# A change to a kernel

A Trainium2 kernel in raw Bass. Each change is traced through the code before it is run; then its result is given, and at the end why.

## The inputs

From the reference program:

~~~python
D_MODEL = 1024
BATCH = 1
SEQ = 256
DEPTH = 1
N_MEM = 256
D_MIX = D_MODEL
HEAD_DIM = 64
NSA_HEADS = 8
NSA_KV_HEADS = 2
NSA_WIDTH = NSA_HEADS * HEAD_DIM
NSA_KV_WIDTH = NSA_KV_HEADS * HEAD_DIM
CONV_WIDTH = D_MIX - NSA_WIDTH
CONV_K = 3
CMP_LEN = 32
CMP_STRIDE = 16
CMP_HIDDEN = 256
SEL_LEN = 64
N_SEL = 16
WINDOW = 512
Q_BLK = 128
ROPE_THETA = 10000.0
XATTN_HEADS = 4
XATTN_HEAD_DIM = D_MODEL // XATTN_HEADS
N_EXPERTS = 32
TOP_K = 4
D_FF = D_MODEL
SWIGLU_LIMIT = 7.0
SWIGLU_ALPHA = 1.702
MOE_BLK = 128
RMS_EPS = 1e-5
NEG_INF = -1e30
FORCED = 1e30
IN_SIZES = (NSA_WIDTH, NSA_KV_WIDTH, NSA_KV_WIDTH, NSA_KV_WIDTH, NSA_KV_WIDTH, NSA_KV_WIDTH, NSA_KV_WIDTH, 3 * NSA_HEADS, CONV_WIDTH, CONV_WIDTH, CONV_WIDTH)
IN_COLS = NSA_WIDTH + 6 * NSA_KV_WIDTH + 3 * NSA_HEADS + 3 * CONV_WIDTH
kernel_name = 'hymba_nsa_shortconv_moe_block'
~~~

The reference program's inputs, by name, type and shape:

~~~text
x: float32 [1, 256, 1024]
mem: float32 [1, 256, 1024]
positions: int32 [1, 256]
g_mix_norm: float32 [1, 1024]
w_mix_in: float32 [1, 1024, 2840]
cmp_pos_k: float32 [1, 32, 64]
cmp_pos_v: float32 [1, 32, 64]
cmp_w1_k: float32 [1, 2048, 256]
cmp_b1_k: float32 [1, 256]
cmp_w2_k: float32 [1, 256, 64]
cmp_w1_v: float32 [1, 2048, 256]
cmp_b1_v: float32 [1, 256]
cmp_w2_v: float32 [1, 256, 64]
conv_w: float32 [1, 3, 512]
g_nsa_out: float32 [1, 512]
g_conv_out: float32 [1, 512]
w_mix_out: float32 [1, 1024, 1024]
g_xattn_norm: float32 [1, 1024]
g_mem_norm: float32 [1, 1024]
w_xq: float32 [1, 1024, 1024]
w_xkv: float32 [1, 1024, 2048]
w_xo: float32 [1, 1024, 1024]
g_moe_norm: float32 [1, 1024]
w_router: float32 [1, 1024, 32]
b_router: float32 [1, 32]
w_gate_up: float32 [1, 32, 1024, 2048]
b_gate_up: float32 [1, 32, 2048]
w_down: float32 [1, 32, 1024, 1024]
b_down: float32 [1, 32, 1024]
g_final: float32 [1024]
~~~

## The kernel

This version passes the check below. Parts that the changes do not touch are left out, as marked.

~~~python
import math
import numpy as np
import concourse.bass as bass
from concourse import mybir
from contextlib import ExitStack
F32 = mybir.dt.float32
F32R = mybir.dt.float32r
BF16 = mybir.dt.bfloat16
I32 = mybir.dt.int32
ALU = mybir.AluOpType
ACT = mybir.ActivationFunctionType
AX = mybir.AxisListType.X
P = 128
BANK = 512
D = 1024
S = 256
T = S // P
KC = D // P
HD = 64
# ... lines 20 to 26 left out
XH, XD = 4, 256
E = 32
FF = 1024
LIM, ALPHA = 7.0, 1.702
SLOTS = 64
ROUNDS = S // SLOTS
RING = 11
FILLS = 6
GU_FILLS = 4
# ... lines 36 to 45 left out
    def link(ins, sem=None):
        sem = default if sem is None else sem
        key = id(sem)
        count[key] = count.get(key, 0) + 1
        ins.then_inc(sem, 1)
        eng.wait_ge(sem, count[key])
    return link
def trunk(nc, x, mem, positions, g_mix_norm, w_mix_in, cmp_pos_k, cmp_pos_v, cmp_w1_k, cmp_b1_k,
# ... lines 54 to 57 left out
    with ctx:
# ... lines 59 to 75 left out
        H = sb("H", [P, T, D])
# ... lines 77 to 81 left out
        XS = XM[:, 0:2048].rearrange("p (t n) -> p t n", t=T)
# ... lines 83 to 85 left out
        MV = mem_raw
        xtf, mtf = XMT[:, 0:2048], XMT[:, 2048:4096]
        XT = xtf.rearrange("p (k n) -> p k n", k=KC)
        ROW_AT = [(R, R_p, kc * ROWC) for kc in range(6)] + [(R, R_p, 22528), (A, A_p, ROWB * ROWC)]
# ... lines 90 to 115 left out
        eps = sb("eps", [P, 1])
        ss = sb("ss", [P, 4])
        rst = sb("rst", [P, 4])
# ... lines 119 to 122 left out
        turn = early_sb([P, T, 32])
# ... lines 124 to 162 left out
        def raw(u):
            base, at = unit_raw(u)
            return base[:, at:at + BANK]
        def low(u):
            base, at = unit_raw(u)
            return (R_p if base is R else A_p)[:, at:at + BANK]
        def high(u):
            if u >= UNITS_O:
                return QK_p[:, u % KC * BANK:(u % KC + 1) * BANK]
            if u >= UNITS:
                at = (12288, 4096)[u // KC - 7] + u % KC * BANK
# ... lines 174 to 212 left out
        U_FIRST = 2
# ... lines 214 to 223 left out
        sq_junk = [QK[:, 2048 + t * D:2048 + (t + 1) * D] for t in range(T)]
        P2T = xtf.rearrange("p (t h m n) -> p t h m n", t=T, h=XH, m=2)
        R_slot = [R[:, f * 4096:(f + 1) * 4096] for f in range(6)]
        ring = [R_slot[0], R_slot[2], R_slot[1], R_slot[3], A[:, 0:4096], XM[:, :], R_slot[4], QK[:, :], R_slot[5], XMT[:, :],
                MK[:, MOE_KEEP:MOE_KEEP + 4096]]
        BW = 2 * FF + D
        BD = BW // 4
        b_raw = convT[:].rearrange("p c n -> p (c n)")[:, 0:BD]
        b_dense = XMT[:, 2048:2048 + 3 * BD // 2].bitcast(BF16).rearrange("p (k n) -> p k n", k=3)
# ... lines 233 to 239 stand in the diff
        early_junk = convT[:].rearrange("p c n -> p (c n)")
        cvf = convT[:].rearrange("p c n -> p (c n)")
        xgT = cvf[:, 0:512].rearrange("p (m n) -> p m n", m=KC)
        selT = cvf[:, 512:768]
        selx = cvf[:, 768:896].rearrange("p (t n) -> p t n", t=T)
        ROW = ROUNDS * E
        keys = mkf[:, 0:T * ROW].rearrange("p (t c) -> p t c", t=T)
# ... lines 247 to 252 stand in the diff
        rtf = A[:, 7680:8192]
        rank = rtf[:, 0:SLOTS]
        lg = rtf[:, 64:128].rearrange("p (t e) -> p t e", t=T)
        gt = rtf[:, 128:192].rearrange("p (t e) -> p t e", t=T)
        eq = rtf[:, 192:256].rearrange("p (t e) -> p t e", t=T)
        cum = rtf[:, 256:320].rearrange("p (t e) -> p t e", t=T)
        gex = rtf[:, 320:384].rearrange("p (t e) -> p t e", t=T)
# ... lines 260 to 271 left out
        gfin = late[:, 0:D]
# ... lines 273 to 276 left out
        ps = ctx.enter_context(nc.psum_tensor("ps", [P, 8 * BANK], F32))
        def bank(i, n=1):
            return ps[:, i * BANK:(i + n) * BANK]
        G_BANK, U_BANK, O_BANK, X_BANK, Y_BANK = 0, 1, 2, 3, 4
# ... lines 281 to 297 left out
        dve_seq, act_seq = sem("dve_seq"), sem("act_seq")
# ... lines 299 to 327 left out
        freed = sem("freed")
        m_selx, m_selg, m_bsel, m_gath, m_xg = sem("m_selx"), sem("m_selg"), sem("m_bsel"), sem("m_gath"), sem("m_xg")
        m_gcl, m_swi, m_sg, m_h = sem("m_gcl"), sem("m_swi"), sem("m_sg"), sem("m_h")
        m_tr, m_hT, m_sgT, m_sTc, m_bias, m_o = (sem("m_tr"), sem("m_hT"), sem("m_sgT"), sem("m_sTc"), sem("m_bias"),
                                                 sem("m_o"))
        m_y, m_xr, m_xT = sem("m_y"), sem("m_xr"), sem("m_xT")
# ... lines 334 to 337 left out
        f_go = sem("f_go")
        f_root = sem("f_root")
        f_out = sem("f_out")
# ... lines 341 to 353 left out
        A_EXP, B_EXP = E - 2, E - 1
# ... lines 355 to 371 left out
        GU_A, GU_B, DN_A = FILLS * A_EXP + GU_FILLS, FILLS * A_EXP + 2 * GU_FILLS, FILLS * A_EXP + 2 * GU_FILLS + FILLS - GU_FILLS
        def spare_slot(j):
            return 6 + j % SPARE
        with nc.Block() as block:
            @block.sync
            def _(sp):
                for t in range(T):
                    sp.dma_start(H[:, t, :], x_v[:, t, :]).then_inc(ld_x[t], 16)
                for kc in range(KC):
                    base, _, at = ROW_AT[kc]
                    sp.dma_start(base[:, at:at + ROWC], w_mix_in[0, kc * P:(kc + 1) * P, 0:ROWC]).then_inc(ld_row[ROW_GROUP[kc][0]], 16)
# ... lines 383 to 405 left out
                sp.dma_start(w_xv, chunked(w_xkv[0, :, D:2 * D])).then_inc(ld_xv, 16)
# ... lines 407 to 409 left out
                sp.dma_start(w_a, chunked(w_xkv[0, :, 0:D])).then_inc(ld_xk, 16)
# ... lines 411 to 415 left out
                sp.dma_start(w_out[:, J:J + CC, :], chunked(w_mix_out[0, NSA:D, :])).then_inc(ld_out, 16)
# ... lines 417 to 420 left out
                for n in range(2):
                    sp.dma_start(w_o2[:, n], chunked(w_xo[0, :, n * BANK:(n + 1) * BANK])).then_inc(ld_o2, 16)
# ... lines 423 to 429 left out
                def fill_half(n, h):
# ... lines 431 to 438 left out
                    dst = ring[slot][:, 2048 * h:2048 * (h + 1)].rearrange("p (c n) -> p c n", c=c.stop - c.start)
                    sp.dma_start(dst, src[:, c, :]).then_inc(arrived[slot], 16)
                for n, (k, j) in enumerate(STREAM):
                    if n == FILLS * G_EXP + 2:
                        sp.wait_ge(dve_flg, 1)
                        more = sp.value_load(flg[0:1, 1:2], min_val=0, max_val=1)
                        with sp.If(more > 0):
                            with sp.Fori(0, ROUNDS - 1) as r:
                                on = sp.value_load(flg[0:1, bass.ds(r + 1, 1)], min_val=0, max_val=1)
                                with sp.If(on > 0):
                                    with sp.Fori(0, E) as e:
                                        for i in range(FILLS):
                                            sp.wait_ge(g_freed, r * (E * FILLS) + e * FILLS + i + 1)
                                            fill(bass.ds(e, 1), i, spare_slot(i)).then_inc(g_arr[i % SPARE], 16)
                            sp.wait_ge(g_done, 1)
                    if n == 2:
                        sp.wait_ge(pe_two, TWO["q", 1])
                        sp.dma_start(b_raw[:, 0:BANK], b_gate_up[0].rearrange("e (q n) -> (e q) n", q=4)).then_inc(ld_bias, 16)
                        sp.dma_start(b_raw[:, BANK:BD], b_down[0].rearrange("e (q n) -> (e q) n", q=4)).then_inc(ld_bias, 16)
                    if n == 5:
# ... lines 459 to 461 left out
                        for part in range(3):
                            rows = b_prt[part * E:(part + 1) * E, :]
                            sp.dma_start(rows[:, 0:2 * FF].rearrange("e (q n) -> e q n", q=4), b_dense[:, part, 0:BANK]).then_inc(ld_bias, 16)
                            sp.dma_start(rows[:, 2 * FF:BW].rearrange("e (q n) -> e q n", q=4), b_dense[:, part, BANK:BD]).then_inc(ld_bias, 16)
# ... lines 466 to 470 left out
                        fill(slice(1, 2), 4, ring_slot(1, 4)).then_inc(arrived[ring_slot(1, 4)], 16)
# ... lines 472 to 479 left out
                    if n in (RING, RING + GU_FILLS):
                        sp.wait_ge(pe_xo, 5 if n == RING else 6)
                        fill_half(n, 0)
                        sp.wait_ge(freed, n - RING + 1)
# ... lines 484 to 486 left out
                    if n >= RING:
                        sp.wait_ge(freed, n - RING + 1)
                    if n == FILLS * E - 1:
                        f = (j - GU_FILLS) * 4 * P
                        halves = w_down[0, k:k + 1, f:f + 4 * P, :].rearrange("o (p h c) n -> p h (o c n)", h=2, c=2)
                        sp.dma_start(ring[ring_slot(k, j)][:, 0:2 * D], halves[:, 0]).then_inc(arrived[ring_slot(k, j)], 16)
                        sp.dma_start(ring[ring_slot(k, j)][:, 2 * D:4 * D], halves[:, 1]).then_inc(ld_last, 16)
                    else:
                        fill(slice(k, k + 1), j, ring_slot(k, j)).then_inc(arrived[ring_slot(k, j)], 16)
                sp.wait_ge(freed, FILLS * A_EXP + GU_FILLS + 2)
# ... lines 497 to 503 stand in the diff
            def _(pool):
                link = links(pool, pool_seq)
                link(nc.gpsimd.memset(ident[:], 0.0))
                nc.gpsimd.affine_select(out=ident[:], in_=ident[:], compare_op=ALU.not_equal, fill=1.0, base=0,
                                        pattern=[[-1, P]], channel_multiplier=1).then_inc(pool_cst, 1)
                nc.gpsimd.memset(ones[:], 1.0).then_inc(pool_cst, 1)
                link(nc.gpsimd.memset(mask[:], 0.0))
                nc.gpsimd.affine_select(out=mask[:], in_=mask[:], compare_op=ALU.is_ge, fill=NEG, base=P,
                                        pattern=[[-1, S]], channel_multiplier=1).then_inc(pool_cst, 1)
# ... lines 513 to 526 left out
                def fold_squares(x):
                    link(nc.gpsimd.tensor_tensor(x[:, :, 0:2, :], x[:, :, 0:2, :], x[:, :, 2:4, :], ALU.add))
                    nc.gpsimd.tensor_tensor(x[:, :, 0, :], x[:, :, 0, :], x[:, :, 1, :], ALU.add).then_inc(pool_mix, 1)
# ... lines 530 to 544 left out
                link(nc.gpsimd.iota(iot.rearrange("p (s n) -> p s n", s=2), pattern=[[0, 2], [1, SLOTS]], base=0,
                                    channel_multiplier=0, allow_small_or_imprecise_dtypes=True), pool_moe)
                for part in range(3):
                    link(nc.gpsimd.iota(bdiff[part * E:(part + 1) * E], pattern=[[0, SLOTS]], base=0, channel_multiplier=1,
# ... lines 549 to 560 left out
            def _(act):
# ... lines 562 to 568 left out
                def x_high(b):
# ... lines 570 to 572 left out
                    for a in range(2):
                        c = 2 * b + a
                        nc.scalar.activation(x_hi[:, c, :], bank(3 + 4 * (b % 2))[:, a * S:(a + 1) * S], ACT.Copy,
                                             scale=gmx[:, c:c + 1]).then_inc(act_xhi, 1)
                def row_high(kc):
# ... lines 578 to 580 left out
                    base, _, at = ROW_AT[kc]
# ... lines 582 to 584 left out
                def unit_high(u):
# ... lines 586 to 602 left out
                    if UNITS <= u < UNITS_O:
                        nc.scalar.activation(high(u), raw(u), ACT.Copy, scale=prm[:, R_XA + kc:R_XA + kc + 1]).then_inc(act_uhi, 1)
                    else:
                        nc.scalar.copy(high(u), raw(u)).then_inc(act_uhi, 1)
# ... lines 607 to 614 left out
                for t in range(T):
                    act.wait_ge(ld_x[t], 16)
                    root(t, H[:, t, :], early_junk).then_inc(act_sqrt, 1)
# ... lines 618 to 631 left out
                def rows_out(t):
                    pr = bank(4 * t, 3)
                    nc.scalar.copy(kraw[:, t], pr[:, NSA:NSA + 768].rearrange("p (k n) -> p k n", k=3)[:, :, 0:P]).then_inc(act_rows, 1)
                    nc.scalar.activation(vrow[:, t, :, :], pr[:, 640:1408].rearrange("p (k n) -> p k n", k=3)[:, :, 0:P],
                                         ACT.Copy, scale=rst[:, t:t + 1]).then_inc(act_rows, 1)
# ... lines 637 to 650 left out
                for t in range(T):
                    nc.scalar.activation(u_sb[:, t, :], bank(UNIT_BANKS[1][t]), ACT.Copy, scale=rst[:, t:t + 1]).then_inc(act_cb, 1)
                    unit_high(19 + t)
                def mem_high(b):
                    act.wait_ge(pe_xmT, 4 + b + 1)
                    for a in range(2):
                        c = 2 * b + a
                        nc.scalar.activation(m_hi[:, c, :], bank((0, 4, 2, 6)[b])[:, a * S:(a + 1) * S], ACT.Copy,
                                             scale=prm[:, R_MEM + c:R_MEM + c + 1]).then_inc(act_xhi, 1)
                def taps_first(i):
# ... lines 661 to 664 left out
                    nc.scalar.activation(conv_y[:, i, :], uT, ACT.Copy, scale=prm[:, R_CW + 8 + i:R_CW + 8 + i + 1]).then_inc(act_cy, 1)
# ... lines 666 to 679 left out
                for t in range(T):
                    nc.scalar.activation(b_sb[:, t, :], bank(UNIT_BANKS[2][t]), ACT.Copy, scale=rst[:, t:t + 1]).then_inc(act_cb, 1)
                act.wait_ge(pe_cT, 1)
                nc.scalar.copy(qT[:, 0:2, :].rearrange("p a n -> p (a n)"), bank(0)).then_inc(act_qkT, 1)
                nc.scalar.copy(qT[:, 2:4, :].rearrange("p a n -> p (a n)"), bank(4)).then_inc(act_qkT, 1)
                nc.scalar.copy(kT.rearrange("p a n -> p (a n)"), bank(2)).then_inc(act_qkT, 1)
# ... lines 686 to 690 left out
                for c in range(CC):
                    nc.scalar.activation(mix_hi[1][:, c, :], conv_y[:, c, :], ACT.Copy,
                                         scale=prm[:, R_CNV + c:R_CNV + c + 1]).then_inc(act_thi, 1)
                def kv_out(i):
                    q, t = i // T, i % T
                    act.wait_ge(pe_unit, (q + 4) * KC)
                    dst = MV if q < 2 else k_rows
                    nc.scalar.activation(dst[:, t, (q % 2) * BANK:(q % 2 + 1) * BANK], bank(UNIT_BANKS[3 + q][t]), ACT.Copy,
                                         scale=rst[:, 2 + t:3 + t]).then_inc(act_kv, 1)
                def exps(n):
# ... lines 701 to 703 left out
                    for g in range(G):
                        for k in range(2):
                            nc.scalar.activation(Pb[:, n % 2, g, k, 0:nk], Pb[:, n % 2, g, k, 0:nk], ACT.Exp,
                                                 bias=nmx[:, n % 2, 2 * g + k:2 * g + k + 1],
                                                 accum_out=smx[:, n % 2, 2 * g + k:2 * g + k + 1]).then_inc(act_e, 1)
# ... lines 709 to 717 left out
                def hidden_out():
                    act.wait_ge(pe_hid, 1)
                    nc.scalar.copy(hid, bank(3)[:, 0:CHID]).then_inc(act_hid, 1)
                def hidden_exp():
                    act.wait_ge(dve_hx, 1)
                    nc.scalar.activation(hy, hy, ACT.Exp, scale=-2.0 * 0.7978845608028654).then_inc(act_hs, 1)
# ... lines 724 to 726 left out
                def cmp_out():
                    act.wait_ge(pe_hid, 5)
                    nc.scalar.copy(PTc, bank(3)).then_inc(act_ce, 1)
                def weight_high(i):
# ... lines 731 to 736 left out
                    nc.scalar.copy(wo_hi[:, c, :], w_out[:, c, :]).then_inc(act_whi, 1)
                def o_high(t):
                    act.wait_ge(pe_pv, t + 1)
                    o = bank(7 if t == 0 else 3).rearrange("p (j n) -> p j n", j=J)
                    for j in range(J):
                        nc.scalar.activation(mix_hi[0][:, j, t * P:(t + 1) * P], o[:, j, :], ACT.Copy,
                                             scale=prm[:, R_NSA + j:R_NSA + j + 1]).then_inc(act_thi, 1)
# ... lines 744 to 776 left out
                nc.scalar.activation(gsr[:, 0:2], bank(3)[:, 0:2], ACT.Sqrt, bias=eps[:], scale=1.0 / CONVW).then_inc(act_sst, 1)
# ... lines 778 to 785 left out
                nc.scalar.activation(gsr[:, 2:4], bank(2)[:, 0:2], ACT.Sqrt, bias=eps[:], scale=1.0 / NSA).then_inc(act_sst, 1)
                def second(what, t, b, dst, scale=None):
                    act.wait_ge(pe_two, TWO[what, t])
                    nc.scalar.activation(dst, bank(b), ACT.Copy, scale=1.0 if scale is None else scale).then_inc(act_two, 1)
                def split_high(what, t, dst):
                    act.wait_ge(pe_two, TWO[what, t])
                    for h in range(2):
                        nc.scalar.copy(dst[:, 4 * h:4 * h + 4, :], bank(4 * t + h).rearrange("p (c n) -> p c n", c=4)).then_inc(act_sp, 1)
                def second_gain(what, t, row):
                    act.wait_ge(pe_two, TWO[what, t])
                    for c in range(4, KC):
                        ins = nc.scalar.activation(h2T[:, c, t * P:(t + 1) * P], bank(4 * t + 1)[:, (c - 4) * P:(c - 3) * P],
                                                   ACT.Copy, scale=prm[:, row + c:row + c + 1])
                    ins.then_inc(act_two, 1)
# ... lines 800 to 803 left out
                for t in range(T):
                    act.wait_ge(dve_h1, T + t + 1)
                    root(t, H[:, t, :], sq_junk[t]).then_inc(act_rt, 1)
# ... lines 807 to 815 left out
                def exps2(t):
                    act.wait_ge(dve_m2, t + 1)
                    act.wait_ge(pe_two, TWO["qT", t])
                    for h in range(XH):
                        nc.scalar.activation(P2[:, t, h, :], bank(4 * t + 2, 2)[:, h * S:(h + 1) * S], ACT.Exp,
                                             bias=cnm[:, XH * t + h:XH * t + h + 1], scale=XD ** -0.5,
                                             accum_out=csm[:, XH * t + h:XH * t + h + 1]).then_inc(act_e2, 1)
                second("qT", 1, 5, last_half(qT2, 1))
                def pv_second(t):
                    act.wait_ge(pe_two, TWO["pv", t])
                    act.wait_ge(dve_sum2, t + 1)
                    for h in (2, 3):
                        ins = nc.scalar.activation(XS[:, t, h * XD:(h + 1) * XD], bank(4 * t + 3)[:, (h - 2) * XD:(h - 1) * XD],
                                                   ACT.Copy, scale=csm[:, XH * t + h:XH * t + h + 1])
                    ins.then_inc(act_two, 1)
                act.wait_ge(ld_bias, 16 * 2)
                nc.scalar.copy(b_dense[:, 0, :], b_raw).then_inc(act_part, 1)
# ... lines 833 to 845 left out
                nc.scalar.copy(b_dense[:, 2, :], b_raw).then_inc(act_part, 1)
# ... lines 847 to 852 left out
                for t in range(T):
                    act.wait_ge(dve_h2, 3 + t)
                    root(t, H[:, t, :], h2_junk).then_inc(act_rt, 1)
                    if t == 0:
                        second_gain("h2T", t, R_MOE)
                for t in range(T):
                    act.wait_ge(dve_ng, t + 1)
                    nc.scalar.activation(gex[:, t, :], lg[:, t, :], ACT.Exp, bias=gneg[:, t:t + 1]).then_inc(act_gx, 1)
                act.wait_ge(m_gath, 1)
                nc.scalar.copy(hmf, bank(X_BANK)).then_inc(m_xr, 1)
                def expert(k):
                    act.wait_ge(m_gcl, k + 1)
                    nc.scalar.activation(sgm, gcl, ACT.Sigmoid, scale=ALPHA).then_inc(m_sg, 1)
                    if k + 1 < E:
                        act.wait_ge(m_gath, k + 2)
                        nc.scalar.copy(hmf, bank(X_BANK)).then_inc(m_xr, 1)
                    act.wait_ge(m_tr, k + 1)
                    nc.scalar.copy(hmf, bank(O_BANK)).then_inc(m_hT, 1)
                    act.wait_ge(freed, FILLS * (k + 1))
                    nc.scalar.copy(orow, bank(O_BANK)).then_inc(m_o, 1)
# ... lines 873 to 876 left out
                with act.If(more > 0):
                    with act.Fori(0, ROUNDS - 1) as r:
                        on = act.value_load(flg[0:1, bass.ds(r + 1, 1)], min_val=0, max_val=1)
                        with act.If(on > 0):
                            with act.Fori(0, E) as e:
                                act.wait_ge(g_gath, r * (2 * E) + e * 2 + 1)
                                nc.scalar.copy(hmf, bank(X_BANK)).then_inc(g_sg, 1)
                                act.wait_ge(g_gcl, r * E + e + 1)
                                nc.scalar.activation(sgm, gcl, ACT.Sigmoid, scale=ALPHA).then_inc(g_sg, 1)
                                act.wait_ge(g_tr, r * E + e + 1)
                                nc.scalar.copy(hmf, bank(O_BANK)).then_inc(g_hT, 1)
                                act.wait_ge(g_freed, r * (E * FILLS) + e * FILLS + FILLS + SPARE)
                                nc.scalar.copy(orow, bank(O_BANK)).then_inc(g_o, 1)
                for k in range(G_EXP, A_EXP):
                    expert(k)
                act.wait_ge(m_gcl, A_EXP + 1)
                nc.scalar.activation(sgm, gcl, ACT.Sigmoid, scale=ALPHA).then_inc(m_sg, 1)
                act.wait_ge(m_gath, B_EXP + 1)
                nc.scalar.copy(hmf, bank(X_BANK)).then_inc(m_xr, 1)
                act.wait_ge(m_tr, A_EXP + 1)
                nc.scalar.copy(hmf, bank(O_BANK)).then_inc(m_hT, 1)
                act.wait_ge(m_gcl, B_EXP + 1)
                nc.scalar.activation(sgm, gcl, ACT.Sigmoid, scale=ALPHA).then_inc(m_sg, 1)
                link(nc.scalar.activation(rst[:, 2:3], eps[:], ACT.Sqrt))
# ... lines 901 to 914 stand in the diff
                link = links(dve, dve_seq)
                V.memset(eps[:], EPS).then_inc(dve_eps, 1)
                dve.wait_ge(pe_prm, 1)
                link(V.tensor_copy(gmx[:], bank(0)[:, 0:KC]), dve_prm)
                def x_low(b, half=range(2)):
                    for a in half:
                        c = 2 * b + a
                        dve.wait_ge(act_xhi, 2 * b + 2)
                        V.scalar_tensor_tensor(x_lo[:, c, :], bank(3 + 4 * (b % 2))[:, a * S:(a + 1) * S], gmx[:, c:c + 1],
                                               x_hi[:, c, :], ALU.mult, ALU.subtract).then_inc(dve_xlo, 1)
                def row_low(kc, cols=range(3)):
                    base, part, at = ROW_AT[kc]
                    for n in cols:
                        w = min(BANK, ROWC - n * BANK)
                        dve.wait_ge(act_rhi, 3 * kc + n + 1)
                        V.tensor_tensor(part[:, at + n * BANK:at + n * BANK + w], base[:, at + n * BANK:at + n * BANK + w],
                                        row_hi[kc % ROWB][:, n * BANK:n * BANK + w], ALU.subtract).then_inc(dve_rlo, 1)
# ... lines 932 to 954 left out
                link(V.tensor_scalar(turn[:], ang[:], 0.15915494309189535, None, ALU.mult))
                link(V.tensor_scalar(turn[:], turn[:], big, None, ALU.add))
                link(V.tensor_scalar(turn[:], turn[:], big, None, ALU.subtract))
# ... lines 958 to 982 left out
                def rope(a1, a2, o1, o2, t, n, shape, sem_last):
# ... lines 984 to 996 left out
                    link(V.tensor_tensor(o2, tmp(ra), tmp(rb), ALU.add), sem_last)
# ... lines 998 to 1055 left out
                def blocks(v):
                    dve.wait_ge(pool_cst, 6)
                    dve.wait_ge(pe_cT, v + 2)
                    for i in range(2):
                        rows = bank(6 - 2 * v)[i * HD:(i + 1) * HD, :].rearrange("p (g c m i) -> p g c m i", g=G, m=8, i=2)
                        for mh in range(2):
                            for g in range(G):
                                V.tensor_tensor(
                                    blk[i * HD:(i + 1) * HD, v, 8 * mh:8 * mh + 8, g * NCMP:(g + 1) * NCMP].rearrange("p m c -> p c m"),
                                    rows[:, g, mh:mh + NCMP, :, i],
                                    prm[i * HD:(i + 1) * HD, R_POS + 16 * v + 8 * mh:R_POS + 16 * v + 8 * mh + 8
                                        ].unsqueeze(1).to_broadcast([HD, NCMP, 8]), ALU.add).then_inc(dve_blk, 1)
# ... lines 1068 to 1312 left out
                def build_selg(dst, c, e):
                    for t in range(T):
                        yield V.tensor_scalar(dst[:, t, :], iot, keys[:, t, c], gtab[:, t, e], ALU.is_equal, ALU.mult)
# ... lines 1316 to 1318 left out
                def col(e):
                    return slice(e, e + 1)
# ... lines 1321 to 1344 left out
                def expert(k):
                    dve.wait_ge(freed, FILLS * k + GU_FILLS)
                    V.tensor_scalar(gcl, bank(G_BANK), LIM, None, ALU.min).then_inc(m_gcl, 1)
                    V.tensor_scalar(ucl, bank(U_BANK), LIM, -LIM, ALU.min, ALU.max).then_inc(m_swi, 1)
                    dve.wait_ge(m_gcl, k + 1)
                    dve.wait_ge(m_swi, 2 * k + 1)
                    V.scalar_tensor_tensor(ucl, ucl, 1.0, gcl, ALU.add, ALU.mult).then_inc(m_swi, 1)
                    dve.wait_ge(m_swi, 2 * k + 2)
                    dve.wait_ge(m_sg, k + 1)
                    V.tensor_tensor(ucl, ucl, sgm, ALU.mult).then_inc(m_h, 1)
# ... lines 1355 to 1357 left out
                    dve.wait_ge(m_sgT, k + 1)
                    V.tensor_copy(selT, bank(G_BANK)[:, 0:S]).then_inc(m_sTc, 1)
                    if k + 2 < E:
                        for ins in build_selx(selx, col(k + 2)):
                            ins.then_inc(m_selx, 1)
                    if k + 1 < E:
                        for ins in build_selg(selg, col(k + 1), col(k + 1)):
                            ins.then_inc(m_selg, 1)
                        dve.wait_ge(m_bias, k + 1)
                        V.tensor_scalar(bsel, bdiff, float(k + 1), None, ALU.is_equal).then_inc(m_bsel, 1)
# ... lines 1368 to 1370 left out
                with dve.If(more > 0):
                    dve.wait_ge(freed, FILLS * G_EXP)
                    dve.wait_ge(m_y, G_EXP)
# ... lines 1374 to 1376 left out
                    with dve.Fori(0, ROUNDS - 1) as r:
                        on = dve.value_load(flg[0:1, bass.ds(r + 1, 1)], min_val=0, max_val=1)
                        with dve.If(on > 0):
                            with dve.Fori(0, E) as e:
                                dve.wait_ge(g_y, r * E + e + 1)
                                for ins in build_selx(g_selx, bass.ds(r * E + e + E, 1)):
                                    ins.then_inc(g_sel, 1)
                                for ins in build_selg(g_selg, bass.ds(r * E + e + E, 1), bass.ds(e, 1)):
                                    ins.then_inc(g_sel, 1)
                                V.tensor_tensor(g_bsel, bdiff, lead[:, bass.ds(e, 1)].to_broadcast([96, SLOTS]),
                                                ALU.is_equal).then_inc(g_sel, 1)
                                dve.wait_ge(g_gath, r * (2 * E) + e * 2 + 2)
                                xg_out(g_xgT).then_inc(g_xg, 1)
                                dve.wait_ge(g_freed, r * (E * FILLS) + e * FILLS + GU_FILLS + SPARE)
                                V.tensor_scalar(gcl, bank(G_BANK), LIM, None, ALU.min).then_inc(g_gcl, 1)
                                V.tensor_scalar(ucl, bank(U_BANK), LIM, -LIM, ALU.min, ALU.max).then_inc(g_swi, 1)
                                dve.wait_ge(g_gcl, r * E + e + 1)
                                dve.wait_ge(g_swi, r * (2 * E) + e * 2 + 1)
                                V.scalar_tensor_tensor(ucl, ucl, 1.0, gcl, ALU.add, ALU.mult).then_inc(g_swi, 1)
                                dve.wait_ge(g_swi, r * (2 * E) + e * 2 + 2)
                                dve.wait_ge(g_sg, r * (2 * E) + e * 2 + 2)
                                V.tensor_tensor(ucl, ucl, sgm, ALU.mult).then_inc(g_h, 1)
                                dve.wait_ge(g_tr, r * E + e + 1)
                                V.tensor_copy(selT, bank(G_BANK)[:, 0:S]).then_inc(g_sTc, 1)
                for k in range(G_EXP, A_EXP):
                    expert(k)
                def swiglu(k):
                    V.tensor_scalar(gcl, bank(G_BANK), LIM, None, ALU.min).then_inc(m_gcl, 1)
                    V.tensor_scalar(ucl, bank(U_BANK), LIM, -LIM, ALU.min, ALU.max).then_inc(m_swi, 1)
                    dve.wait_ge(m_gcl, k + 1)
                    dve.wait_ge(m_swi, 2 * k + 1)
                    V.scalar_tensor_tensor(ucl, ucl, 1.0, gcl, ALU.add, ALU.mult).then_inc(m_swi, 1)
                    dve.wait_ge(m_swi, 2 * k + 2)
                    dve.wait_ge(m_sg, k + 1)
                    V.tensor_tensor(ucl, ucl, sgm, ALU.mult).then_inc(m_h, 1)
                dve.wait_ge(freed, GU_A)
                swiglu(A_EXP)
                dve.wait_ge(m_xT, B_EXP + 1)
# ... lines 1415 to 1436 stand in the diff
                def tr(dst, src):
                    k = src.shape[0]
                    return nc.tensor.transpose(dst, src, ident[0:k, 0:k])
                def keep_warm(n, b=0):
                    for _ in range(n):
                        mm(bank(b)[:, 0:P], ident[:], ident[:], start=True, stop=True)
                def x_transposes(b):
                    if b >= 2:
                        pe.wait_ge(dve_xlo, 2 * (b - 1))
                    for t in range(T):
                        pe.wait_ge(ld_x[t], 16)
                        for a in range(2):
                            c = 2 * b + a
                            last = tr(bank(3 + 4 * (b % 2))[:, a * S + t * P:a * S + (t + 1) * P], H[:, t, c * P:(c + 1) * P])
                    last.then_inc(pe_xmT, 1)
                def split_mm(o, hi, lo, whi, wlo, kc):
                    mm(o, hi, whi, start=(kc == 0), stop=False)
                    mm(o, lo, whi, start=False, stop=False)
                    return mm(o, hi, wlo, start=False, stop=(kc == KC - 1))
                def rows(kc):
                    pe.wait_ge(dve_xlo, kc + 1)
                    _, part, at = ROW_AT[kc]
                    for n, w in ((0, BANK), (1, BANK), (2, ROWC - 2 * BANK)):
                        pe.wait_ge(dve_rlo, 3 * kc + n + 1)
                        for t in range(T):
                            tok = slice(t * P, (t + 1) * P)
                            last = split_mm(bank(4 * t + n)[:, 0:w], x_hi[:, kc, tok], x_lo[:, kc, tok],
                                            row_hi[kc % ROWB][:, n * BANK:n * BANK + w], part[:, at + n * BANK:at + n * BANK + w], kc)
# ... lines 1465 to 1468 left out
                tr(bank(0)[:, 0:KC], gm_rows[:]).then_inc(pe_prm, 1)
# ... lines 1470 to 1623 left out
                def cmp_scores():
                    pe.wait_ge(dve_ckv, 2)
                    for t in range(T):
                        for j in range(J):
                            for g in range(G):
                                gp = slice(g * HD, (g + 1) * HD)
                                at = 384 + t * 60 + j * 15
# ... lines 1631 to 1680 left out
                at = [0, U_FIRST]
# ... lines 1682 to 1813 left out
                def router(t, chunks):
                    for kc in chunks:
                        last = mm(bank(4 * t + 2)[:, 0:E], h2T[:, kc, t * P:(t + 1) * P], w_late[:, kc, :],
                                  start=(kc == 0), stop=(kc == KC - 1))
                    return last
                def four_transposes(n, src):
                    for c in range(4 * n, 4 * n + 4):
                        last = tr(bank(4 + n)[:, (c % 4) * P:(c % 4 + 1) * P], src[:, c * P:(c + 1) * P])
# ... lines 1822 to 1824 left out
                eight_transposes("h2T", 0, H[:, 0, :])
                four_transposes(0, H[:, 1, :])
# ... lines 1827 to 1830 left out
                def y_start(t, cols=range(2)):
                    for n in cols:
                        mm(bank(Y_BANK + 2 * t + n), ident[:], H[:, t, n * BANK:(n + 1) * BANK], start=True, stop=False,
                           skip_group_check=True)
                pe.wait_ge(dve_h2, 4)
                four_transposes(1, H[:, 1, :])
# ... lines 1837 to 1843 left out
                mm(bank(3)[:, 0:E], tri, gt[:, 0, :], start=True, stop=True).then_inc(pe_cnt, 1)
                mm(bank(7)[:, 0:E], ones[:, 0:1].to_broadcast([P, P]), gt[:, 0, :], start=True, stop=False)
                pe.wait_ge(dve_g, 2)
                mm(bank(7)[:, 0:E], tri, gt[:, 1, :], start=False, stop=True).then_inc(pe_cnt, 1)
                for t in range(T):
                    last = mm(bank(2)[0:1, E:2 * E], ones[:, 0:1], gt[:, t, :], start=(t == 0), stop=(t == 1))
                last.then_inc(pe_cnt, 1)
                def gather(sel):
                    for t in range(T):
                        for s in range(2):
                            last = mm(bank(X_BANK)[s * SLOTS:(s + 1) * SLOTS, :], sel[:, t, :], H[:, t, s * BANK:(s + 1) * BANK],
                                      start=(t == 0), stop=(t == 1), skip_group_check=True)
                    return last
                def gather_transposes():
                    rows = hmf.rearrange("p (a n c) -> p a c n", a=2, c=2)
                    for a in range(2):
# ... lines 1860 to 1868 stand in the diff
                    for c in range(2):
                        for b, at in ((G_BANK, 0), (U_BANK, FF)):
                            for s in range(2):
                                last = mm(bank(b)[s * SLOTS:(s + 1) * SLOTS, :], xg[:, 4 * (j % 2) + 2 * c + j // 2, :],
                                          w[:, c * 2 * FF + at + s * BANK:c * 2 * FF + at + (s + 1) * BANK], start=False,
                                          stop=(j == 3 and c == 1), skip_group_check=True)
                        if c == 0 and half is not None:
                            last.then_inc(half, 1)
                    return last
# ... lines 1878 to 1884 stand in the diff
                h_split = ucl.rearrange("p (n c) -> p c n", c=4)
                def h_transposes(b=O_BANK):
                    for c in range(4):
                        last = tr(bank(b)[:, c * P:(c + 1) * P], h_split[:, c, :])
                    return last
                def sel_transposes(sel):
# ... lines 1891 to 1900 stand in the diff
                gather(selx).then_inc(m_gath, 1)
                pe.wait_ge(m_xr, 1)
                gather_transposes().then_inc(m_xT, 1)
                pe.wait_ge(ld_bias, 16 * (2 + 6))
                def scatter_rows(k):
                    pe.wait_ge(m_o, k)
                    pe.wait_ge(m_sTc, k)
                    scatter(0)
                    scatter(1).then_inc(m_y, 1)
                def expert(k):
                    pe.wait_ge(m_bsel, k + 1)
                    if k >= 1:
                        pe.wait_ge(m_sTc, k)
                    bias(G_BANK, 0, bsel)
                    pe.wait_ge(m_xg, k + 1)
                    bias(U_BANK, FF, bsel)
                    for j in range(GU_FILLS):
                        pe.wait_ge(arrived[ring_slot(k, j)], ring_at(k, j))
                        gate_up(j, xgT, ring[ring_slot(k, j)], pe_xo if (k, j) == (0, 0) else None).then_inc(freed, 1)
# ... lines 1920 to 1934 left out
                    pe.wait_ge(m_selg, T * (k + 1))
                    sel_transposes(selg).then_inc(m_sgT, 1)
                    pe.wait_ge(m_hT, k + 1)
                    bias(O_BANK, 2 * FF, bsel).then_inc(m_bias, 1)
                    for i in range(FILLS - GU_FILLS):
                        j = GU_FILLS + i
                        pe.wait_ge(arrived[ring_slot(k, j)], ring_at(k, j))
                        if (k, i) == (0, 0):
                            down(i, ring[ring_slot(k, j)], part=range(2)).then_inc(pe_xo, 1)
                            down(i, ring[ring_slot(k, j)], part=range(2, 4)).then_inc(freed, 1)
                        else:
                            down(i, ring[ring_slot(k, j)]).then_inc(freed, 1)
# ... lines 1947 to 1950 left out
                with pe.If(more > 0):
                    with pe.Fori(0, ROUNDS - 1) as r:
                        on = pe.value_load(flg[0:1, bass.ds(r + 1, 1)], min_val=0, max_val=1)
                        with pe.If(on > 0):
                            with pe.Fori(0, E) as e:
# ... lines 1956 to 1960 left out
                                bias(G_BANK, 0, g_bsel)
                                bias(U_BANK, FF, g_bsel)
# ... lines 1963 to 1968 left out
                                sel_transposes(g_selg).then_inc(g_tr, 1)
                                pe.wait_ge(g_hT, r * E + e + 1)
                                bias(O_BANK, 2 * FF, g_bsel)
                                for i in range(FILLS - GU_FILLS):
                                    j = GU_FILLS + i
                                    pe.wait_ge(g_arr[j % SPARE], r * (32 * E) + e * 32 + 16 * (j // SPARE + 1))
                                    down(i, ring[spare_slot(j)]).then_inc(g_freed, 1)
                                pe.wait_ge(g_o, r * E + e + 1)
                                pe.wait_ge(g_sTc, r * E + e + 1)
                                scatter(0)
                                scatter(1).then_inc(g_y, 1)
                    mm(bank(G_BANK)[:, 0:P], ident[:], ident[:], start=True, stop=True).then_inc(g_done, 1)
                for k in range(G_EXP, A_EXP):
                    expert(k)
# ... lines 1983 to 1989 stand in the diff
                    for j in range(GU_FILLS):
                        pe.wait_ge(arrived[ring_slot(k, j)], ring_at(k, j))
                        gate_up(j, xgT, ring[ring_slot(k, j)]).then_inc(freed, 1)
                def down_ready(k, i):
                    j = GU_FILLS + i
                    pe.wait_ge(arrived[ring_slot(k, j)], ring_at(k, j))
                    return ring[ring_slot(k, j)]
                gate_up_all(A_EXP)
                pe.wait_ge(m_selx, T * (B_EXP + 1))
                gather(selx).then_inc(m_gath, 1)
                pe.wait_ge(m_xr, B_EXP + 1)
                pe.wait_ge(m_swi, 2 * A_EXP + 1)
# ... lines 2002 to 2022 stand in the diff
                down(1, w_last, U_BANK, hT_b, range(2))
# ... lines 2024 to 2032 stand in the diff
        'b_gate_up', 'w_down', 'b_down', 'g_final']
def kernel(**inputs):
    import concourse.bacc as _bacc
    from concourse.bass_utils import run_bass_kernel_spmd as _run
    nc = _bacc.Bacc("TRN2", target_bir_lowering=False, num_devices=1)
    arrays, args = {}, []
    half = HD // 2
    freq = (10000.0 ** (-np.arange(half) / half)).astype(np.float32).reshape(1, half)
# ... lines 2041 to 2044 left out
    args.append(nc.dram_tensor("out_0", (1, S, D), F32, kind="ExternalOutput").ap())
# ... lines 2046 to 2048 left out
~~~

## The check

Each version is built for the chip and then run in the instruction-level simulator with its race detector on. The run must end, and the outputs must be finite and agree with the reference within bounds. A version can fail by a data race, a semaphore race, a deadlock, NaN or inf, wrong values, a read of memory that it has not written, or a refusal by the build. The simulator fills memory that was never written with NaN and refuses most reads of bytes that still belong to an earlier tile.

## Change 1, to the kernel above

~~~diff
--- before.py
+++ after.py
@@ -233,7 +233,7 @@
         b_prt = A[0:96, 4096:4096 + BW // 2].bitcast(BF16)
         gcl, ucl, sgm, hmf, orow = (A[:, 5632 + 512 * i:6144 + 512 * i] for i in range(5))
         hTm = hmf.rearrange("p (c n) -> p c n", c=4)
-        hT_b, selT_b, orow_b = sgm.rearrange("p (c n) -> p c n", c=4), gcl[:, 0:S], hmf
+        hT_b, selT_two, orow_two = sgm.rearrange("p (c n) -> p c n", c=4), [gcl[:, 0:S], gcl[:, S:2 * S]], [orow, hmf]
         junk = [A[:, 6144:7168], A[:, 6144:7168]]
         h2T = A[:, 5632:7680].rearrange("p (k n) -> p k n", k=KC)
         h2_junk = convT[:].rearrange("p c n -> p (c n)")[:, 384:896].bitcast(BF16)
@@ -247,6 +247,7 @@
         gtab = mkf[:, 256:320].rearrange("p (t c) -> p t c", t=T)
         selg = mkf[:, 320:576].rearrange("p (t n) -> p t n", t=T)
         iot = mkf[:, 576:704]
+        selg_ba = selT.rearrange("p (t n) -> p t n", t=T)
         bdiff = cvf[0:96, 896:960]
         bsel = cvf[0:96, 960:992].bitcast(BF16)
         lead = cvf[0:96, 992:992 + E]
@@ -497,7 +498,10 @@
                 sp.dma_start(gfin, g_final.rearrange("(a n) -> a n", a=1).to_broadcast([P, D])).then_inc(ld_end, 16)
                 for i in range(2 * T):
                     t, cols = i // 2, slice(i % 2 * BANK, (i % 2 + 1) * BANK)
-                    sp.wait_ge(f_out, i + 1)
+                    if i == 2 * T - 1:
+                        sp.wait_ge(f_go, T + 1)
+                    else:
+                        sp.wait_ge(f_out, i + 1)
                     sp.dma_start(out_v[:, t, cols], H[:, t, cols]).then_inc(st_out, 16)
                 sp.wait_ge(st_out, 16 * 2 * T)
             @block.gpsimd
@@ -901,14 +905,16 @@
                 act.wait_ge(m_tr, B_EXP + 1)
                 nc.scalar.copy(sgm, bank(X_BANK)).then_inc(m_hT, 1)
                 act.wait_ge(freed, DN_A)
-                nc.scalar.copy(orow, bank(O_BANK)).then_inc(m_o, 1)
+                nc.scalar.copy(orow_two[0][0:SLOTS, :], bank(O_BANK)[0:SLOTS, :]).then_inc(m_o, 1)
                 act.wait_ge(freed, FILLS * E)
-                nc.scalar.copy(orow_b, bank(U_BANK)).then_inc(m_o, 1)
+                nc.scalar.copy(orow_two[0][SLOTS:P, :], bank(U_BANK)[SLOTS:P, :]).then_inc(m_o, 1)
                 for t in range(T):
                     act.wait_ge(f_go, t + 1)
                     link(nc.scalar.activation(junk[t], bank(Y_BANK + 2 * t, 2), ACT.Square, accum_out=ss[:, t:t + 1]))
                     nc.scalar.activation(rst[:, t:t + 1], ss[:, t:t + 1], ACT.Sqrt, bias=eps[:], scale=1.0 / D
                                          ).then_inc(f_root, 1)
+                act.wait_ge(f_root, T + 1)
+                nc.scalar.activation(H[:, T - 1, BANK:D], H[:, T - 1, BANK:D], ACT.Copy, scale=rst[:, T - 1:T]).then_inc(f_go, 1)
             @block.vector
             def _(dve):
                 V = nc.vector
@@ -1415,22 +1421,33 @@
                 xg_out(xgT).then_inc(m_xg, 1)
                 dve.wait_ge(m_bias, A_EXP + 1)
                 V.tensor_scalar(bsel, bdiff, float(B_EXP), None, ALU.is_equal).then_inc(m_bsel, 1)
-                dve.wait_ge(m_sgT, A_EXP + 1)
-                V.tensor_copy(selT, bank(G_BANK)[:, 0:S]).then_inc(m_sTc, 1)
-                for ins in build_selg(selg, col(B_EXP), col(B_EXP)):
-                    ins.then_inc(m_selg, 1)
+                dve.wait_ge(m_y, A_EXP)
+                for t in range(T):
+                    for dst, at, e in ((selg, SLOTS, B_EXP), (selg_ba, 0, B_EXP), (selg_ba, SLOTS, A_EXP)):
+                        V.tensor_scalar(dst[:, t, at:at + SLOTS], iot[:, 0:SLOTS], keys[:, t, col(e)], gtab[:, t, col(e)],
+                                        ALU.is_equal, ALU.mult).then_inc(m_selg, 1)
                 dve.wait_ge(freed, GU_B)
                 swiglu(B_EXP)
-                dve.wait_ge(m_sgT, B_EXP + 1)
-                V.tensor_copy(selT_b, bank(G_BANK)[:, 0:S]).then_inc(m_sTc, 1)
+                dve.wait_ge(m_sgT, B_EXP)
+                V.tensor_copy(gcl, bank(G_BANK)).then_inc(m_sTc, 1)
+                dve.wait_ge(freed, DN_A)
+                V.tensor_copy(orow_two[1][SLOTS:P, :], bank(O_BANK)[SLOTS:P, :]).then_inc(m_sTc, 1)
+                dve.wait_ge(freed, FILLS * E)
+                V.tensor_copy(orow_two[1][0:SLOTS, :], bank(U_BANK)[0:SLOTS, :]).then_inc(m_sTc, 1)
                 dve.wait_ge(ld_end, 16)
                 for t in range(T):
-                    dve.wait_ge(f_root, t + 1)
-                    link(V.reciprocal(rst[:, t:t + 1], rst[:, t:t + 1]))
-                    for n in range(2):
+                    dve.wait_ge(f_go, t + 1)
+                    for n in (1, 0):
                         cols = slice(n * BANK, (n + 1) * BANK)
-                        V.scalar_tensor_tensor(H[:, t, cols], bank(Y_BANK + 2 * t + n), rst[:, t:t + 1], gfin[:, cols],
-                                               ALU.mult, ALU.mult).then_inc(f_out, 1)
+                        link(V.tensor_tensor(H[:, t, cols], bank(Y_BANK + 2 * t + n), gfin[:, cols], ALU.mult))
+                dve.wait_ge(f_root, 1)
+                link(V.reciprocal(rst[:, 0:1], rst[:, 0:1]))
+                for n in range(2):
+                    cols = slice(n * BANK, (n + 1) * BANK)
+                    V.tensor_scalar(H[:, 0, cols], H[:, 0, cols], rst[:, 0:1], None, ALU.mult).then_inc(f_out, 1)
+                dve.wait_ge(f_root, 2)
+                link(V.reciprocal(rst[:, 1:2], rst[:, 1:2]), f_root)
+                V.tensor_scalar(H[:, 1, 0:BANK], H[:, 1, 0:BANK], rst[:, 1:2], None, ALU.mult).then_inc(f_out, 1)
             @block.tensor
             def _(pe):
                 mm = nc.tensor.matmul
@@ -1860,9 +1877,10 @@
                         for c in range(2):
                             last = tr(bank(U_BANK)[:, (2 * a + c) * P:(2 * a + c + 1) * P], rows[:, a, c, :])
                     return last
-                def bias(b, at, which):
+                def bias(b, at, which, turn=0):
                     for s in range(2):
-                        last = mm(bank(b)[s * SLOTS:(s + 1) * SLOTS, :], which, b_prt[:, at + s * BANK:at + (s + 1) * BANK],
+                        half = s ^ turn
+                        last = mm(bank(b)[half * SLOTS:(half + 1) * SLOTS, :], which, b_prt[:, at + s * BANK:at + (s + 1) * BANK],
                                   start=True, stop=False, skip_group_check=True)
                     return last
                 def gate_up(j, xg, w, half=None):
@@ -1878,7 +1896,8 @@
                 def down(i, w, o=O_BANK, h=hTm, part=range(4)):
                     for c in part:
                         for s in range(2):
-                            last = mm(bank(o)[s * SLOTS:(s + 1) * SLOTS, :], h[:, c, i * SLOTS:(i + 1) * SLOTS],
+                            half = s if o == O_BANK else 1 - s
+                            last = mm(bank(o)[half * SLOTS:(half + 1) * SLOTS, :], h[:, c, i * SLOTS:(i + 1) * SLOTS],
                                       w[:, c * D + s * BANK:c * D + (s + 1) * BANK], start=False,
                                       stop=(i == 1 and c == 3), skip_group_check=True)
                     return last
@@ -1891,10 +1910,15 @@
                     for t in range(T):
                         last = tr(bank(G_BANK)[:, t * P:(t + 1) * P], sel[:, t, :])
                     return last
-                def scatter(t, selT=selT, orow=orow):
+                def scatter(t):
                     for s in range(2):
                         last = mm(bank(Y_BANK + 2 * t + s), selT[s * SLOTS:(s + 1) * SLOTS, t * P:(t + 1) * P],
                                   orow[s * SLOTS:(s + 1) * SLOTS, :], start=False, stop=False, skip_group_check=True)
+                    return last
+                def scatter_two(t):
+                    for s in range(2):
+                        last = mm(bank(Y_BANK + 2 * t + s), selT_two[s][:, t * P:(t + 1) * P], orow_two[s], start=False, stop=False,
+                                  skip_group_check=True)
                     return last
                 keep_warm(2)
                 pe.wait_ge(m_selx, T)
@@ -1983,7 +2007,10 @@
                 scatter_rows(A_EXP)
                 def gate_up_all(k):
                     pe.wait_ge(m_bsel, k + 1)
-                    pe.wait_ge(m_sTc, k)
+                    if k == A_EXP:
+                        pe.wait_ge(m_sTc, A_EXP)
+                    else:
+                        pe.wait_ge(m_gcl, A_EXP + 1)
                     bias(G_BANK, 0, bsel)
                     pe.wait_ge(m_xg, k + 1)
                     bias(U_BANK, FF, bsel)
@@ -2002,21 +2029,19 @@
                 gather_transposes().then_inc(m_xT, 1)
                 pe.wait_ge(m_h, A_EXP + 1)
                 h_transposes().then_inc(m_tr, 1)
-                pe.wait_ge(m_selg, T * (A_EXP + 1))
-                sel_transposes(selg).then_inc(m_sgT, 1)
                 pe.wait_ge(m_hT, A_EXP + 1)
                 bias(O_BANK, 2 * FF, bsel).then_inc(m_bias, 1)
                 gate_up_all(B_EXP)
                 down(0, down_ready(A_EXP, 0)).then_inc(freed, 1)
                 pe.wait_ge(m_h, B_EXP + 1)
                 h_transposes(X_BANK).then_inc(m_tr, 1)
-                pe.wait_ge(m_selg, T * (B_EXP + 1))
-                sel_transposes(selg).then_inc(m_sgT, 1)
-                bias(U_BANK, 2 * FF, bsel).then_inc(m_bias, 1)
+                pe.wait_ge(m_selg, T * (A_EXP + 1) + 3 * T)
+                for s, sel in ((0, selg), (1, selg_ba)):
+                    for t in range(T):
+                        last = tr(bank(G_BANK)[:, (2 * s + t) * P:(2 * s + t + 1) * P], sel[:, t, :])
+                last.then_inc(m_sgT, 1)
+                bias(U_BANK, 2 * FF, bsel, 1).then_inc(m_bias, 1)
                 down(1, down_ready(A_EXP, 1)).then_inc(freed, 1)
-                pe.wait_ge(m_o, B_EXP)
-                scatter(0)
-                scatter(1).then_inc(m_y, 1)
                 pe.wait_ge(m_hT, B_EXP + 1)
                 down(0, down_ready(B_EXP, 0), U_BANK, hT_b).then_inc(freed, 1)
                 w_last = down_ready(B_EXP, 1)
@@ -2024,9 +2049,9 @@
                 pe.wait_ge(ld_last, 16)
                 down(1, w_last, U_BANK, hT_b, range(2, 4)).then_inc(freed, 1)
                 pe.wait_ge(m_o, E)
-                pe.wait_ge(m_sTc, E)
-                for t in range(T):
-                    scatter(t, selT_b, orow_b).then_inc(f_go, 1)
+                pe.wait_ge(m_sTc, A_EXP + 3)
+                for t in range(T):
+                    scatter_two(t).then_inc(f_go, 1)
 _INS = ['x', 'mem', 'positions', 'g_mix_norm', 'w_mix_in', 'cmp_pos_k', 'cmp_pos_v', 'cmp_w1_k', 'cmp_b1_k',
         'cmp_w2_k', 'cmp_w1_v', 'cmp_b1_v', 'cmp_w2_v', 'conv_w', 'g_nsa_out', 'g_conv_out', 'w_mix_out',
         'g_xattn_norm', 'g_mem_norm', 'w_xq', 'w_xkv', 'w_xo', 'g_moe_norm', 'w_router', 'b_router', 'w_gate_up',
~~~

### Trace

1. The diff, in order.
 - Names: `selT_two` (two halves of `gcl`), `orow_two` = `[orow, hmf]`, and `selg_ba` over `selT`, which is `cvf[:, 512:768]`.
 - SP: the last store waits `f_go >= T + 1` instead of `f_out`.
 - ACT: two half-partition copies into `orow`. A final in-place scale of `H[:, 1, 512:1024]` follows, behind `f_root >= T + 1`, and increments `f_go`.
 - DVE: six half-width selection builds, a full-bank copy of G into `gcl`, and two half copies into `hmf`. In the tail, the products with `gfin` now start after `f_go`. The reciprocals and scalings come afterwards, the second reciprocal linked on `f_root`.
 - PE: `bias` and `down` can swap partition halves, there is a new `scatter_two`, and the waits change. One selection transpose block and one scatter with its `m_y` are removed.

2. Are the two experts paired correctly? `iot` holds 0..63 twice. After the builds `selg` is [A | B] and `selg_ba` is [B | A] along the slots. Each transpose puts these on partitions 0:64 and 64:128. `orow_two[0]` takes rows 0:64 from O_BANK, which is A with columns 0:512. Its rows 64:128 come from U_BANK, where `down` uses `half = 1 - s`, so s=0 lands there: B with columns 0:512. `orow_two[1]` takes U rows 0:64 (B, s=1) and O rows 64:128 (A, s=1), matching `selg_ba`. `bias(U_BANK, 2 * FF, bsel, 1)` swaps the same way. The layout is consistent.

3. Do the counts on the selection path meet?
 - `m_selg`: 2 × 31 = 62 from expert 0 through A_EXP, plus 6 is 68. PE waits `T * 31 + 6` = 68.
 - `m_sgT`: 30 from the expert loop, then 1, giving 31 = `B_EXP`.
 - `m_sTc`: 30 + 1 + 2 = 33 = `A_EXP + 3`.
 - `m_o`: 30 + 2 = 32 = `E`.
 - `freed`: DN_A = 180 + 8 + 2 = 190, the value after A's second down.
 All are reachable.

4. Could the new builds overwrite `selT` early? `dve.wait_ge(m_y, A_EXP)` means 30 scatters are complete, the last being expert 29's, which reads `selT`. Expert 29's selection transposes precede that scatter on PE, so old `selg` is also free. The half write at SLOTS overwrites DVE's own earlier build, with many later DVE operations and waits between them. No current reader is disturbed.

5. `gcl` and `hmf` reuse. `gcl` is last read by B's sigmoid and by the B swiglu product. `swiglu` waits `m_sg` at 32, and its `m_swi` wait covers the product. The G bank copy reads 512 columns, and four 128-column transposes write exactly those. Those transposes follow PE's `m_h` wait, so DVE and G-bank use are separated. `hmf` holds A's transposed hidden rows. The DVE writes to it start only after `freed >= 190`, when both of A's downs have read them.

6. Bank use at O_BANK and U_BANK. ACT reads O partitions 0:64 while DVE may read O partitions 64:128, and both do the opposite halves on U. The Trainium skill's PSUM page says different 32-partition quadrants of one bank may be accessed together. These are disjoint quadrants, so no conflict arises.

7. PE's replaced wait before B's gate bias is `m_gcl >= 31`, which completes DVE's clamp read of G for A. U is covered earlier by `m_swi >= 2 * A_EXP + 1`, and by `m_xg` for the gathered transposes. With A's selection transpose gone, nothing else sits in G then.

8. The tail, Y banks. ACT waits `f_go >= t + 1`, then Square reads `bank(Y_BANK + 2 * t, 2)`. DVE now waits on the same `f_go >= t + 1`, then reads bank 5 and bank 4 for t=0. The old code had DVE wait for `f_root`, after the Square. Is anything now ordering these? No line does. The reverse order `(1, 0)` only separates them by timing: ACT starts in 4, DVE in 5. All four quadrants are used by both. The PSUM page says that two different engines on one bank and quadrant collide even when both read. This exposure is possible but depends on timing and on whether the detector counts read against read.

9. The tail, `f_root`. ACT increments it twice. DVE waits 2, then runs `link(V.reciprocal(rst[:, 1:2], rst[:, 1:2]), f_root)`. The helper does `count[key] = count.get(key, 0) + 1`, `ins.then_inc(sem, 1)`, `eng.wait_ge(sem, count[key])`. Does the wait cover the reciprocal? This is the only printed DVE link on `f_root`, so the count is 1. The emitted wait is `f_root >= 1`. The value is already at least 2, so the wait is met before the reciprocal finishes; waiting for its own increment needs 3.

10. What follows that hollow wait? The next DVE instruction is `V.tensor_scalar(H[:, 1, 0:BANK], H[:, 1, 0:BANK], rst[:, 1:2], ...)`. It reads as a pointer scalar the very bytes that the reciprocal writes. The Trainium skill's Vector page says DRAIN does not make a same-engine read-after-write safe, and names a [P,1] result used as the next operation's scalar as read stale. No other wait stands between them. For t=0 the plain `link` uses `dve_seq` with its own running count, and that pair is ordered.

11. The other users of these semaphores. ACT's `f_root >= 3` needs both of its increments and the reciprocal's, so its scaling of `H[:, 1, 512:1024]` is ordered, and the linked product wrote those bytes. `f_go` reaches 3 only after ACT's scaling. SP's waits on `f_out` of 1, 2 and 3 are met by three increments. No hang is seen.

12. Weighing. Layout, counts and buffer reuse close. The unordered write and read of `rst[:, 1:2]` on DVE stands on every schedule, because the link's wait is already satisfied. The shared Y-bank reads add a second, schedule-dependent exposure of the same class. The forecast is a data race, with the `rst` pair met as the certain one.

Verdict before the run: it fails with a data race (chance of passing: 8 in 100).

### Result

The version failed with a data race.

~~~text
PsumBankConflict: PSUM bank conflict (core 0): Activation READ(ps) and the earlier DVE READ(ps) both use PSUM bank 5, partitions 0-31, and nothing orders them: the earlier instruction is DVE instruction #739 and engine Activation is only synchronized with DVE instructions through #738.
Prior Instruction I-3179 : DVE TensorTensor wait:S[f_go]>=1 out=[dt.float32@H_set+512:[[2048, 128], [1, 512]]] in=[dt.float32@ps_set+2560:[[4096, 128], [1, 512]], dt.float32@XMT_set+512:[[4096, 128], [1, 512]]] op=AluOpType.mult  update:S[dve_seq]++1
Current Instruction I-1637 : ACT Activation wait:S[f_go]>=1 out=[dt.float32@A_set+6144:[[8192, 128], [1, 1024]], dt.float32@ss_set:[[4, 128], [1, 1]]] in=[dt.float32@ps_set+2048:[[4096, 128], [1, 1024]], 0, 1, 0] func=ActivationFunctionType.Square  update:S[act_seq]++1
~~~

## Trying a fix

Step 8 found it: ACT's `Square` I-1637 and DVE's `gfin` product I-3179 (#739) both read bank 5 behind only `f_go>=1`. A count raised by `Square`, placed on `f_root`, must gate the products, keeping their overlap with the root. Step 9's hollow wait is mended too.

~~~diff
--- before.py
+++ after.py
@@ -911,8 +911,9 @@
                 for t in range(T):
                     act.wait_ge(f_go, t + 1)
-                    link(nc.scalar.activation(junk[t], bank(Y_BANK + 2 * t, 2), ACT.Square, accum_out=ss[:, t:t + 1]))
+                    nc.scalar.activation(junk[t], bank(Y_BANK + 2 * t, 2), ACT.Square, accum_out=ss[:, t:t + 1]).then_inc(f_root, 1)
+                    act.wait_ge(f_root, 2 * t + 1)
                     nc.scalar.activation(rst[:, t:t + 1], ss[:, t:t + 1], ACT.Sqrt, bias=eps[:], scale=1.0 / D
                                          ).then_inc(f_root, 1)
-                act.wait_ge(f_root, T + 1)
+                act.wait_ge(f_root, 2 * T + 1)
                 nc.scalar.activation(H[:, T - 1, BANK:D], H[:, T - 1, BANK:D], ACT.Copy, scale=rst[:, T - 1:T]).then_inc(f_go, 1)
             @block.vector
@@ -1437,15 +1438,16 @@
                 dve.wait_ge(ld_end, 16)
                 for t in range(T):
-                    dve.wait_ge(f_go, t + 1)
+                    dve.wait_ge(f_root, 2 * t + 1)
                     for n in (1, 0):
                         cols = slice(n * BANK, (n + 1) * BANK)
                         link(V.tensor_tensor(H[:, t, cols], bank(Y_BANK + 2 * t + n), gfin[:, cols], ALU.mult))
-                dve.wait_ge(f_root, 1)
+                dve.wait_ge(f_root, 2)
                 link(V.reciprocal(rst[:, 0:1], rst[:, 0:1]))
                 for n in range(2):
                     cols = slice(n * BANK, (n + 1) * BANK)
                     V.tensor_scalar(H[:, 0, cols], H[:, 0, cols], rst[:, 0:1], None, ALU.mult).then_inc(f_out, 1)
-                dve.wait_ge(f_root, 2)
-                link(V.reciprocal(rst[:, 1:2], rst[:, 1:2]), f_root)
+                dve.wait_ge(f_root, 2 * T)
+                V.reciprocal(rst[:, 1:2], rst[:, 1:2]).then_inc(f_root, 1)
+                dve.wait_ge(f_root, 2 * T + 1)
                 V.tensor_scalar(H[:, 1, 0:BANK], H[:, 1, 0:BANK], rst[:, 1:2], None, ALU.mult).then_inc(f_out, 1)
             @block.tensor
~~~

`f_root` now counts Square, root, Square, root and second reciprocal as 1 to 5. Products wait for 1 and 3, after each `Square` has read its banks; the reciprocals wait for 2 and 4; both users of the second reciprocal wait for 5. No semaphore is added and no wait cycle appears. The risk is that the detector objects to interleaved counts from ACT, or that a later fault was hidden; in-order ACT increments make the first unlikely. Chance of passing: 89 in 100.

The patched version passed the check.

The run confirms that the patched version passes; it was not run on a chip. The patch cures the bank fault and gives up the overlap of each product with its tile's `Square`. "must gate the products" is too strong: `Square` waiting for the products would order the pair as well. The mended reciprocal wait follows from the code, but no run tested that hunk alone. No further place to mend shows.

## Why change 1 failed

The rule is exclusion by bank and quadrant: no two of TensorE, ScalarE and VectorE may be in one PSUM bank and quadrant at once, reads included. It comes from the Trainium skill's PSUM page, and the check enforces it. Before the change, `dve.wait_ge(f_root, t + 1)` put DVE's reads behind ACT's linked `Square`.

On a chip the harm comes where the reads overlap: that page reports a ScalarE read with a VectorE read raising `PSUM_COLLISION` and returning wrong data. Such an overlap is likely here, not run.

The trace in hindsight. The forecast of a data race was right, but step 12 put the weight on the wrong pair: it calls the `rst` pair "met as the certain one", while the message names the bank reads that step 8 had found. Step 12 also calls those reads "schedule-dependent"; the checker reported them because "nothing orders them". The result settles step 8's doubt: read against read counts, and the check's report does not depend on timing, as step 8 supposed that it might.

The hollow wait of steps 9 and 10 is a second fault by the code, but no run reported it. In the patched version the reciprocal's own increment makes `f_root` 5, and DVE waits for 5.

To carry over. When a change lets two of TensorE, ScalarE and VectorE use the same PSUM bank and the same quadrant, look for a wait that orders the two, even when both only read. Accesses to different quadrants of one bank, as in step 6, need no such order. Treat a missing order as a fault, not as a matter of timing.
